# A change to a kernel

A Trainium2 kernel in Tile for eight cores. Each change is traced through the code before it is run; then its result is given, and at the end why.

## The inputs

From the reference program:

~~~python
D_MODEL = 1024
BATCH = 1
SEQ = 256
DEPTH = 4
CHUNK = 64
Q_BLOCK = 128
N_MIXERS = 3
RMS_EPS = 1e-6
NEG_INF = -1e30
SB_HEADS = 16
SB_HEAD_DIM = 64
MLA_HEADS = 16
MLA_NOPE = 64
MLA_ROPE = 32
MLA_V = 64
MLA_Q_RANK = 384
MLA_KV_RANK = 256
ROPE_THETA = 10000.0
SWA_Q_HEADS = 16
SWA_KV_HEADS = 4
SWA_HEAD_DIM = 64
SWA_WINDOW = 128
SWA_WINDOW_CHUNKS = SWA_WINDOW // CHUNK
SWA_KEYS = SWA_WINDOW_CHUNKS * CHUNK
REL_BUCKETS = 32
REL_MAX_DIST = 128
FFN_HIDDEN = -(-8 * D_MODEL // (3 * 256)) * 256
N_SB = (DEPTH + 2) // 3
N_MLA = (DEPTH + 1) // 3
N_SWA = DEPTH // 3
kernel_name = 'interleaved_stickbreak_mla_swa_sink_trunk'
_drawn_inputs = setup_float32
def setup_float32(seed: int = 0) -> dict:
    key = jax.random.key(0)
    ks = iter(jax.random.split(key, 32))
    def w(shape, fan_in):
        return jax.random.normal(next(ks), shape, jnp.float32) * fan_in ** -0.5
    def gain(shape):
        return 1.0 + 0.02 * jax.random.normal(next(ks), shape, jnp.float32)
    def small(shape, s=0.02):
        return s * jax.random.normal(next(ks), shape, jnp.float32)
    D = D_MODEL
    swa_qkv_w = (SWA_Q_HEADS + 2 * SWA_KV_HEADS) * SWA_HEAD_DIM
    return {
        'x': jax.random.normal(next(ks), (BATCH, SEQ, D), jnp.float32),
        'attn_norm': gain((DEPTH, D)),
        'ffn_norm': gain((DEPTH, D)),
        'final_norm': gain((D,)),
        'rel_bias': small((REL_BUCKETS, SWA_Q_HEADS), 0.5),
        'sb_w_qkv': w((N_SB, D, 3 * SB_HEADS * SB_HEAD_DIM), D),
        'sb_w_o': w((N_SB, SB_HEADS * SB_HEAD_DIM, D), SB_HEADS * SB_HEAD_DIM),
        'mla_w_down': w((N_MLA, D, MLA_Q_RANK + MLA_KV_RANK + MLA_ROPE), D),
        'mla_q_norm': gain((N_MLA, MLA_Q_RANK)),
        'mla_kv_norm': gain((N_MLA, MLA_KV_RANK)),
        'mla_w_uq': w((N_MLA, MLA_Q_RANK, MLA_HEADS * (MLA_NOPE + MLA_ROPE)), MLA_Q_RANK),
        'mla_w_ukv': w((N_MLA, MLA_KV_RANK, MLA_HEADS * (MLA_NOPE + MLA_V)), MLA_KV_RANK),
        'mla_w_o': w((N_MLA, MLA_HEADS * MLA_V, D), MLA_HEADS * MLA_V),
        'swa_w_qkv': w((N_SWA, D, swa_qkv_w), D),
        'swa_b_qkv': small((N_SWA, swa_qkv_w)),
        'swa_sinks': small((N_SWA, SWA_Q_HEADS), 0.5),
        'swa_w_o': w((N_SWA, SWA_Q_HEADS * SWA_HEAD_DIM, D), SWA_Q_HEADS * SWA_HEAD_DIM),
        'swa_b_o': small((N_SWA, D)),
        'ffn_w_gate': w((DEPTH, D, FFN_HIDDEN), D),
        'ffn_w_up': w((DEPTH, D, FFN_HIDDEN), D),
        'ffn_w_down': w((DEPTH, FFN_HIDDEN, D), FFN_HIDDEN),
    }
def setup_float32(seed=0):
    import zlib
    import numpy as np
    out = dict(_drawn_inputs(seed))
    spreads = {}
    factors = {'final_norm': 9.047,
     'mla_q_norm': 8.0,
     'mla_kv_norm': 8.0,
     'swa_b_qkv': 21.956,
     'swa_sinks': 64.0,
     'swa_b_o': 22.312,
     'rel_bias': 6.766}
    for name, (base, spread) in spreads.items():
        noise = np.random.default_rng([zlib.crc32(name.encode()), seed]).standard_normal(out[name].shape)
        drawn = base * np.exp(spread * noise) if base else spread * noise
        out[name] = __import__('jax').numpy.asarray(drawn.astype(out[name].dtype))
    for name, factor in factors.items():
        out[name] = (out[name] * factor).astype(out[name].dtype)
    return out
def setup_inputs():
    return {k: jnp.asarray(v).astype(jnp.bfloat16) for k, v in setup_float32(0).items()}
~~~

## The kernel

This version passes the check below. Parts that the changes do not touch are left out, as marked.

~~~python
import contextlib
import math
from collections import deque
import numpy as np
import ml_dtypes
import concourse.bass as bass
from concourse import mybir
BF = mybir.dt.bfloat16
F32 = mybir.dt.float32
HF = mybir.dt.float16
ACT = mybir.ActivationFunctionType
ALU = mybir.AluOpType
AX = mybir.AxisListType
ALL8 = ("core_a", "core_b", "hbm")
NEG = -1e30
GROUPS = [list(range(8))]
def input_shard_spec():
    return {
        "ffn_norm": (None, ALL8),
        "final_norm": (ALL8,),
        "rel_bias": (None, ALL8),
        "sb_w_o": (None, None, ALL8),
# ... lines 23 to 32 left out
def _t5_bucket(rel):
    nb, max_exact = 16, 8
    n = np.abs(rel)
    n_safe = np.maximum(n, 1).astype(np.float32)
    large = max_exact + (np.log(n_safe / max_exact) / math.log(128 / max_exact) * (nb - max_exact)).astype(np.int32)
    large = np.minimum(large, nb - 1)
    return np.where(rel > 0, nb, 0) + np.where(n < max_exact, n, large)
# ... lines 40 to 66 left out
def kernel(tc, ins, outs):
    nc = tc.nc
    with contextlib.ExitStack() as es:
        _Kernel(tc, ins, outs, es).build()
class _Event:
    time = None
class _Proc:
    def __init__(self, gen, clock):
        self.gen, self.clock, self.req, self.t = gen, clock, None, clock
class _Engine:
    def __init__(self, plan, eng, name):
        self.plan, self.eng, self.name = plan, eng, name
    def __getattr__(self, fn):
        call = getattr(self.eng, fn)
        def issue(*args, **kw):
            inst = call(*args, **kw)
            out = kw.get("out", args[0] if args else None)
            n = 1
            for d in list(out.shape)[1:]:
                n *= d
            if self.name == "PE":
                us = max(25, n * 0.53) / 1000
                if fn == "matmul" and args[1].dtype == F32:
                    us *= 4
            elif self.name == "DVE":
                us = (100 + n) / 960
            elif self.name == "ACT":
                us = (130 + n) / 1400
            else:
                us = 0.1
            self.plan.op(self.name, us, inst)
            return inst
        return issue
LAT = {"PE": 0.2, "DVE": 0.14, "ACT": 0.16, "POOL": 0.1, "SP": 0.1}
class _Kernel:
    def op(self, eng, us, inst):
        p = self.cur
        s = max(p.t + (LAT[p.eng] if p.eng not in (None, eng) else 0.0), self.free[eng])
        p.t = self.free[eng] = s + us
        p.eng = eng
        if eng in ("DVE", "ACT"):
            self.anchors.append((p.t, inst))
    def spawn(self, gen):
        p = _Proc(gen, self.cur.t + LAT[self.cur.eng] if self.cur is not None and self.cur.eng else 0.0)
        self.procs.append(p)
        self.step(p, p.clock)
    def step(self, p, now):
        prev, self.cur = getattr(self, "cur", None), p
        p.t, p.eng = now, None
        try:
            p.req = next(p.gen)
        except StopIteration:
            p.req = None
            self.procs.remove(p)
        if p.eng is not None:
            p.clock = max(p.t + LAT[p.eng], getattr(p, "arrive", 0.0))
        else:
            p.clock = max(p.clock, now)
        self.cur = prev
    def start_of(self, p):
        r = p.req
        if isinstance(r, _Event):
            return None if r.time is None else max(p.clock, r.time)
        if callable(r):
            return max(p.clock, r())
        return max(p.clock, self.free[r])
    def run(self):
        while self.procs:
            c = [(x, i) for i, x in enumerate(map(self.start_of, self.procs)) if x is not None]
            assert c, [p.req for p in self.procs]
            now, i = min(c)
            self.step(self.procs[i], now)
    def __init__(self, tc, ins, outs, es):
        self.tc, self.nc, self.ins, self.out = tc, tc.nc, ins, outs[0]
        nc = tc.nc
        self.free = {e: 0.0 for e in ("PE", "DVE", "ACT", "POOL", "SP", "DMA")}
        self.procs, self.anchors, self.cur = [], [], None
        self.vec, self.act = _Engine(self, nc.vector, "DVE"), _Engine(self, nc.scalar, "ACT")
        self.pe = _Engine(self, nc.tensor, "PE")
        self.mm = self.pe.matmul
        self.loaded = {}
        cb_np, cf_np = _constants()
        self.cb_d = nc.inline_tensor(cb_np, name="cb_const")
        self.cf_d = nc.inline_tensor(cf_np, name="cf_const")
        self.W = es.enter_context(tc.sbuf_pool(name="wts", bufs=1))
        self.C = es.enter_context(tc.sbuf_pool(name="cst", bufs=1))
        self.G = es.enter_context(tc.sbuf_pool(name="gat", bufs=1))
        self.S = es.enter_context(tc.sbuf_pool(name="act", bufs=2))
        self.S1 = es.enter_context(tc.sbuf_pool(name="act1", bufs=1))
        self.P = es.enter_context(tc.psum_pool(name="ps", bufs=4))
        self.D = es.enter_context(tc.tile_pool(name="dram", bufs=1, space=bass.MemoryType.DRAM))
        es.enter_context(tc.manual_schedule())
        self.es = es
        self.st = [dict(), dict()]
        self.queue = deque()
        self.w = {}
    def ld(self, tile_ap, src):
        return self.nc.sync.dma_start(out=tile_ap, in_=src)
    def add(self, us, name, fn):
        self.queue.append((us, name, fn))
    def load_ev(self, name):
        return self.loaded.setdefault(name, _Event())
    def loader(self):
        lead = 0.5
        while self.queue:
            yield lambda: max(self.free["DMA"] - lead, self.free["SP"])
            now = self.cur.t
            us, name, fn = self.queue.popleft()
            insts = fn()
            if not isinstance(insts, (list, tuple)):
                insts = [insts]
            after = None
            for t, inst in reversed(self.anchors[-400:]):
                if t <= now and (after is None or t > after[0]):
                    after = (t, inst)
            if after is not None:
                self.tc.add_manual_dep(
                    insts[0].ins, after[1].ins.name,
                    mybir.DependencyInfo(mybir.DependencyClass.Sync, mybir.DependencyReason.DATA), reason="paced load")
            self.cur.eng = "SP"
            self.free["SP"] = now + 0.1
            self.cur.t = now + 0.1
            self.free["DMA"] = max(now + 1.0, self.free["DMA"]) + us
            if not any(n == name for _, n, _ in self.queue):
                self.load_ev(name).time = self.free["DMA"] + 0.9
    def plan_loads(self):
        W, C, ins, w, ld, add = self.W, self.C, self.ins, self.w, self.ld, self.add
        pid, kv = self.pid, self.pid // 2
        def tile(name, pool, shape, dt=BF, tag=None):
            if name not in w:
                w[name] = pool.tile(shape, dt, name=tag or name)
            return w[name]
        def qkv(j):
            name = f"qkv{j}"
            for s in (1, 0, 2):
                add(1.5, name, lambda s=s: ld(tile(name, W, [128, 8, 384], tag="sbqkv")[:, :, s * 128:(s + 1) * 128],
                    ins["sb_w_qkv"][j, :, bass.ds(pid * 128 + s * 1024, 128)].rearrange("(k p) c -> p k c", p=128)))
        def wo(l, src):
            for h in range(2):
                add(0.73, f"wo{l}", lambda h=h: ld(tile(f"wo{l}", W, [128, 8, 128])[:, h * 4:h * 4 + 4, :],
                    src[h * 512:h * 512 + 512, :].rearrange("(k p) c -> p k c", p=128)))
        def gu(l):
            for hk in range(2):
                for nm in ("gate", "up"):
                    add(1.0, f"gu{l}", lambda hk=hk, nm=nm: ld(tile(f"{nm}{l}", W, [128, 8, 352], tag=f"{nm}{l % 3}")[:, hk * 4:hk * 4 + 4, :],
                        ins[f"ffn_w_{nm}"][l, hk * 512:hk * 512 + 512, :].rearrange("(k p) c -> p k c", p=128)))
        def dn(l):
            v = ins["ffn_w_down"][l]
            for u in range(2):
                add(0.73, f"dn{l}", lambda u=u: ld(tile(f"wd{l}", W, [128, 2, 1024], tag=f"wd{l % 3}")[:, u, :], v[u * 128:u * 128 + 128, :]))
            add(0.55, f"dn{l}", lambda: ld(tile(f"wt{l}", W, [96, 1024], tag=f"wt{l % 3}")[:], v[256:352, :]))
        def small(us, name, key, pool, shape, dt, sub, src):
            add(us, name, lambda: ld(sub(tile(key, pool, shape, dt)), src))
        qkv(0)
        small(0.36, "own", "xin", C, [128, 2, 128], BF, lambda a: a[:], ins["x"][0, :, bass.ds(pid * 128, 128)].rearrange("(a p) c -> p a c", p=128))
        G9 = [128, 9]
        small(0.22, "own", "gains", C, G9, BF, lambda a: a[:, 0:4], ins["attn_norm"][:, bass.ds(pid * 128, 128)].rearrange("l p -> p l"))
        small(0.22, "own", "gains", C, G9, BF, lambda a: a[:, 4:8], ins["ffn_norm"][:, :].rearrange("l p -> p l"))
        small(0.06, "own", "gains", C, G9, BF, lambda a: a[:, 8:9], ins["final_norm"][:].rearrange("(p o) -> p o", o=1))
        wo(0, ins["sb_w_o"][0])
        gu(0)
        dn(0)
        nb = self.cb_d.shape[1]
        small(0.7, "cst", "cb2", C, [128, nb - 512], BF, lambda a: a[:], self.cb_d[:, 512:nb])
        small(0.4, "mw", "wukv", W, [128, 2, 256], BF, lambda a: a[:], ins["mla_w_ukv"][0].rearrange("(k p) c -> p k c", p=128))
        for k in range(3):
            small(0.3, "mw", "wuq", W, [128, 3, 2, 128], BF, lambda a, k=k: a[:, k, :, 0:96],
                  ins["mla_w_uq"][0, k * 128:(k + 1) * 128, :].rearrange("p (h c) -> p h c", h=2))
        small(0.1, "mw", "mg", C, [128, 5], BF, lambda a: a[:, 0:3], ins["mla_q_norm"][0].rearrange("(k p) -> p k", p=128))
        small(0.1, "mw", "mg", C, [128, 5], BF, lambda a: a[:, 3:5], ins["mla_kv_norm"][0].rearrange("(k p) -> p k", p=128))
        small(0.75, "mw", "cf", C, [128, 512], F32, lambda a: a[:], self.cf_d[:, :])
        for hk in range(4):
            add(0.96, "wdn", lambda hk=hk: ld(tile("wdn", W, [128, 8, 672])[:, hk * 2:hk * 2 + 2, :],
                ins["mla_w_down"][0, hk * 256:hk * 256 + 256, :].rearrange("(k p) c -> p k c", p=128)))
        wo(1, ins["mla_w_o"][0])
        gu(1)
        dn(1)
        bqkv = ins["swa_b_qkv"]
        C3 = [128, 3]
        small(0.05, "sws", "bsw", C, C3, BF, lambda a: a[:, 0:1], bqkv[0, bass.ds(pid * 128, 128)].rearrange("(p o) -> p o", o=1))
        small(0.05, "sws", "bsw", C, C3, BF, lambda a: a[0:64, 1:2], bqkv[0, bass.ds(kv * 64 + 1024, 64)].rearrange("(p o) -> p o", o=1))
        small(0.05, "sws", "bsw", C, C3, BF, lambda a: a[64:128, 1:2], bqkv[0, bass.ds(kv * 64 + 1024, 64)].rearrange("(p o) -> p o", o=1))
        small(0.05, "sws", "bsw", C, C3, BF, lambda a: a[:, 2:3], ins["swa_b_o"][:, :].rearrange("o p -> p o"))
        small(0.05, "sws", "bv", C, [128, 64], BF, lambda a: a[:], bqkv[0, bass.ds(kv * 64 + 1280, 64)].partition_broadcast(128))
        small(0.05, "sws", "snk", C, [128, 2], BF, lambda a: a[:], ins["swa_sinks"][0].partition_broadcast(128))
        small(0.05, "sws", "relb", C, [32, 2], BF, lambda a: a[:], ins["rel_bias"][:, :])
        WS = [128, 8, 256]
        qs = ins["swa_w_qkv"]
        for c0, n, src, us in ((128, 64, kv * 64 + 1024, 0.73), (192, 64, kv * 64 + 1280, 0.73), (0, 128, pid * 128, 1.46)):
            small(us, "wsw", "wsw", W, WS, BF, lambda a, c0=c0, n=n: a[:, :, c0:c0 + n],
                  qs[0, :, bass.ds(src, n)].rearrange("(k p) c -> p k c", p=128))
        wo(2, ins["swa_w_o"][0])
        gu(2)
        dn(2)
        qkv(1)
        wo(3, ins["sb_w_o"][1])
        gu(3)
        small(0.1, "gfin", "gfin", C, [128, 128], BF, lambda a: a[:], ins["final_norm"][:].partition_broadcast(128))
        dn(3)
    def bcast(self, dst, src, pat="R p f -> S p R f", kind="repeat", us=0.75):
        s = next(self.semi)
        inc = self.cc.remote_dma_broadcast_einops(dst[:], src, remote_sem=s, **{kind: pat})
        self.cc.wait_inc(s, inc, acquire=[dst[:]])
        self.op("POOL", 0.1, None)
        p = self.cur
        self.free["DMA"] = max(p.t + 0.4, self.free["DMA"]) + us
        p.arrive = self.free["DMA"] + 0.3
    def ps(self, t):
        return self.P.tile([128, 512], F32, name=f"ps{t}")
    def stats(self, k, t, src, ev, gcol):
        S, s = self.S, self.st[t]
        xr = S.tile([128, 128], F32, name=f"xr{t}")
        yield "DVE"
        self.vec.tensor_tensor(out=xr[:], in0=src, in1=s["x"][:], op=ALU.add)
        s["x"] = xr
        yield "ACT"
        sq = S.tile([128, 128], BF, name=f"sq{t}")
        self.act.activation(sq[:], xr[:], ACT.Square)
        yield "PE"
        pt = self.ps(t)
        self.mm(pt[0:1, 0:128], self.onec[:, 0:1], sq[:], start=True, stop=True)
        yield "DVE"
        row = S.tile([1, 128], F32, name=f"row{t}")
        self.vec.tensor_copy(row[:], pt[0:1, 0:128])
        yield "POOL"
        self.bcast(self.RW[k][t], row[:], "R p f -> S (R p) f", us=0.02)
        if gcol is not None:
            self.spawn(self.gained(t, gcol))
        yield "PE"
        pt = self.ps(t)
        rw = self.RW[k][t]
        self.mm(pt[:, 0:128], self.ones8[:, 0:128], rw[:], start=True, stop=True)
        self.mm(pt[:, 128:129], rw[:], self.ones8[:, 0:1], start=True, stop=True)
        yield "ACT"
        ln = S.tile([128, 129], F32, name=f"ln{t}")
        self.act.activation(ln[:], pt[:, 0:129], ACT.Ln, scale=1.0 / 1024, bias=self.eps[:])
        r = S.tile([128, 129], F32, name=f"r{k}{t}")
        self.act.activation(r[:], ln[:], ACT.Exp, scale=-0.5)
        s["r"] = r
        self.done(ev)
    def gained(self, t, col):
        yield "DVE"
        xg = self.S.tile([128, 128], F32, name=f"xgr{t}")
        self.vec.tensor_scalar(xg[:], self.st[t]["x"][:], col, None, op0=ALU.mult)
        self.st[t]["xg"] = xg
    def done(self, ev):
        ev.time = self.cur.t + LAT[self.cur.eng]
    def gain(self, l, k):
        return self.gf[:, k * 4 + l:k * 4 + l + 1]
    def start(self):
        nc, C, ins = self.nc, self.C, self.ins
        nc.scalar.preload_act_table_set("natural_log_exp_and_others")
        cb = C.tile([128, 512], BF, name="cb")
        self.ld(cb[:, 0:128], self.cb_d[:, 0:128])
        xn = [C.tile([128, 1024], BF, name=f"xn{t}") for t in range(2)]
        for t in range(2):
            self.ld(xn[t][:], ins["x"][0, t * 128:t * 128 + 128, :])
        g0 = C.tile([128, 8], BF, name="g0")
        nc.scalar.dma_start(out=g0[:], in_=ins["attn_norm"][0].rearrange("(k p) -> p k", p=128))
        nc.scalar.dma_start(out=cb[:, 128:512], in_=self.cb_d[:, 128:512])
        pid = nc.sync.partition_id()
        self.pid = pid
        self.ident, self.sbmask, self.tri, self.full8 = [cb[:, i * 128:(i + 1) * 128] for i in range(4)]
        self.free["DMA"] = 4.0
        self.free["ACT"] = 1.4
        self.free["SP"] = 1.5
        self.plan_loads()
        self.ones8 = C.tile([8, 129], F32, name="ones8")
        onef = C.tile([128, 128], F32, name="onef")
        self.onec = C.tile([128, 128], BF, name="onec")
        self.eps = C.tile([128, 1], F32, name="eps")
        for tl, val in ((self.eps, 1e-6), (onef, 1.0), (self.ones8, 1.0), (self.onec, 1.0)):
            nc.vector.memset(tl[:], val)
        G = self.G
        self.XG = [[G.tile([128, 8, 128], HF, name=f"xg{k}{t}") for t in range(2)] for k in range(2)]
        self.RW = [[G.tile([8, 128], F32, name=f"rw{k}{t}") for t in range(2)] for k in range(2)]
        self.OG = [G.tile([128, 8, 128], HF, name=f"og{t}") for t in range(2)]
        self.DG = [G.tile([128, 8, 128], HF, name=f"dg{t}") for t in range(2)]
        self.FG = [G.tile([128, 8, 65], F32, name=f"fg{t}") for t in range(2)]
        self.X0 = [C.tile([128, 8, 128], HF, name=f"x0{t}") for t in range(2)]
        self.Qz = [C.tile([128, 2, 128], HF, name=f"qz{t}") for t in range(2)]
        self.Vz = [[C.tile([128, 384], HF, name=f"vz{k}{t}") for t in range(2)] for k in range(2)]
        self.KR = [C.tile([128, 128], F32, name=f"kr{t}") for t in range(2)]
        for t in range(2):
            nc.gpsimd.memset(self.Qz[t][:], 0.0)
            nc.gpsimd.memset(self.KR[t][:], 1.0)
            for k in range(2):
                nc.gpsimd.memset(self.Vz[k][t][:], 0.0)
        shared = [a[:] for k in self.XG for a in k] + [a[:] for k in self.RW for a in k] + [a[:] for a in self.OG]
        shared += [a[:] for a in self.DG] + [a[:] for a in self.FG]
        self.cc = self.es.enter_context(self.tc.collective(replica_groups=GROUPS, shared_outs=shared, sems=60))
        self.semi = iter(self.cc.sems)
        self.identh = C.tile([128, 128], HF, name="identh")
        self.identf = C.tile([128, 128], F32, name="identf")
        self.g0f = C.tile([128, 8], F32, name="g0f")
        self.gf = C.tile([128, 9], F32, name="gf")
        self.xn, self.onef, self.g0 = xn, onef, g0
        self.rev = [[[_Event(), _Event()] for t in range(2)] for l in range(4)]
        self.kvev = [[_Event(), _Event()] for l in range(4)]
        self.ownev = [_Event(), _Event()]
        self.prepev = [_Event() for _ in range(4)]
        nc.vector.tensor_copy(self.identf[:], self.ident)
    def init_x(self, t):
        S, xn = self.S, self.xn
        self.cur.clock = 3.5 + t
        self.spawn(self.init_r(t))
        yield "PE"
        pt = self.P.tile([128, 8, 128], BF, name=f"ps{t}")
        for k in range(8):
            self.pe.transpose(pt[:, k, :], xn[t][:, k * 128:(k + 1) * 128], self.ident)
        if t == 0:
            yield "DVE"
            self.vec.tensor_copy(self.g0f[:], self.g0[:])
        yield "DVE"
        x0 = self.X0[t]
        for a, b in ((0, 3), (3, 5)):
            self.vec.tensor_tensor(out=x0[:, a:b, :], in0=pt[:, a:b, :],
                                   in1=self.g0f[:, a:b].unsqueeze(2).to_broadcast([128, b - a, 128]), op=ALU.mult)
        self.cur.t -= 0.7
        for k in range(5, 8):
            self.act.activation(x0[:, k, :], pt[:, k, :], ACT.Copy, scale=self.g0f[:, k:k + 1])
    def init_r(self, t):
        S, C = self.S, self.C
        self.cur.clock = 3.2 + t
        yield "ACT"
        junk = self.S1.tile([128, 1024], BF, name="junk")
        ssq = C.tile([128, 1], F32, name=f"ssq{t}")
        self.act.activation(junk[:], self.xn[t][:], ACT.Square, accum_out=ssq[:])
        yield "ACT"
        ln = C.tile([128, 1], F32, name=f"ln0{t}")
        self.act.activation(ln[:], ssq[:], ACT.Ln, scale=1.0 / 1024, bias=self.eps[:])
        r = self.S.tile([128, 129], F32, name=f"r0{t}")
        self.act.activation(r[:, 128:129], ln[:], ACT.Exp, scale=-0.5)
        yield "DVE"
        dg = C.tile([128, 128], F32, name=f"dg0{t}")
        self.vec.tensor_scalar(dg[:], self.identf[:], r[:, 128:129], None, op0=ALU.mult)
        yield "PE"
        pr = self.ps(t)
        self.mm(pr[:, 0:128], self.onef[:], dg[:], start=True, stop=True)
        yield "ACT"
        self.act.copy(r[:, 0:128], pr[:, 0:128])
        self.st[t]["r"] = r
        self.done(self.rev[0][0][t])
    def own_x(self):
        yield self.load_ev("own")
        yield "DVE"
        self.vec.tensor_copy(self.gf[:], self.w["gains"][:])
        self.vec.tensor_copy(self.identh[:], self.ident)
        for t in range(2):
            yield "PE"
            px = self.P.tile([128, 128], BF, name=f"ps{t}")
            self.pe.transpose(px[:], self.w["xin"][:, t, :], self.ident)
            yield "ACT"
            xr = self.S.tile([128, 128], F32, name=f"xr{t}")
            self.act.copy(xr[:], px[:])
            self.st[t]["x"] = xr
            yield from self.gained(t, self.gain(0, 1))
            self.done(self.ownev[t])
    def acc(self, out, w, x, start=True, stop=True):
        for r in range(8):
            self.mm(out, w(r), x(r), start=(start and r == 0), stop=(stop and r == 7), skip_group_check=True)
    def vout(self, vz):
        return vz[:].rearrange("p (h c) -> p h c", h=2)[:, :, 0:64]
    def send_o(self, t, po):
        yield "ACT"
        om = self.S.tile([128, 128], HF, name=f"om{t}")
        self.act.copy(om[:], po[:, 0:128])
        yield "POOL"
        self.bcast(self.OG[t], om[:])
    def softmax_av(self, t, pl, n, vts, sink):
        S, mm, vec, act = self.S1, self.mm, self.vec, self.act
        nk = n // 128
        yield "DVE"
        nm = S.tile([128, 2], F32, name=f"nm{t}")
        vec.tensor_reduce(nm[:], pl, AX.X, ALU.max, negate=True)
        self.free["DVE"] += n * 2 / 960
        self.cur.t = self.free["DVE"]
        if sink is not None:
            vec.tensor_tensor(out=nm[:], in0=nm[:], in1=sink[:], op=ALU.min)
        yield "ACT"
        sm = S.tile([128, 2], F32, name=f"sm{t}")
        p = S.tile([128, 2, 256], HF, name=f"p{t}")
        for h in range(2):
            act.activation(p[:, h, 0:n], pl[:, h, :], ACT.Exp, bias=nm[:, h:h + 1], accum_out=sm[:, h:h + 1])
        if sink is not None:
            d = S.tile([128, 2], F32, name=f"sd{t}")
            vec.tensor_tensor(out=d[:], in0=nm[:], in1=sink[:], op=ALU.subtract)
            self.cur.eng = "ACT"
            se = S.tile([128, 2], F32, name=f"se{t}")
            act.activation(se[:], d[:], ACT.Exp)
        yield "DVE"
        if sink is not None:
            vec.tensor_tensor(out=sm[:], in0=sm[:], in1=se[:], op=ALU.add)
        ri = S.tile([128, 2], F32, name=f"ri{t}")
        vec.reciprocal(ri[:], sm[:])
        pn = S.tile([128, 2, 256], HF, name=f"pn{t}")
# ... lines 463 to 465 left out
        pt = self.P.tile([128, 2, 2, 128], HF, name=f"ps{t}")
        pT = S.tile([128, 2, 2, 128], HF, name=f"pT{t}")
        for h in range(2):
            for kt in range(nk):
                self.pe.transpose(pt[:, h, kt, :], pn[:, h, kt * 128:(kt + 1) * 128], self.identh[:])
        yield "DVE"
        vec.tensor_copy(pT[:, 0, 0:nk, :], pt[:, 0, 0:nk, :])
        self.cur.t -= 0.3
        act.copy(pT[:, 1, 0:nk, :], pt[:, 1, 0:nk, :])
        yield "PE"
        po = self.ps(t)
        for h in range(2):
            for kt in range(nk):
                mm(po[:, 0:128], vts[kt][:, h * 128:(h + 1) * 128], pT[:, h, kt, :],
                   start=(h == 0 and kt == 0), stop=(h == 1 and kt == nk - 1))
        yield from self.send_o(t, po)
    def sb(self, l, t):
        S, mm, vec, act = self.S1, self.mm, self.vec, self.act
        yield self.load_ev(f"qkv{l // 3}")
        w = self.w[f"qkv{l // 3}"]
        x = self.X0[t] if l == 0 else self.XG[0][t]
        yield "PE"
        pq = self.ps(t)
# ... lines 489 to 495 left out
        kT = S.tile([128, 128], HF, name=f"kT{t}")
        self.kts[t] = kT
        Qz = self.Qz[t]
        vec.tensor_tensor(out=kT[:], in0=pq[:, 128:256], in1=ra[:, 0:128], op=ALU.mult)
        vec.tensor_tensor(out=Qz[0:64, 0, :], in0=pq[0:64, 0:128], in1=ra[0:64, 0:128], op=ALU.mult)
        vec.tensor_tensor(out=Qz[64:128, 1, :], in0=pq[64:128, 0:128], in1=ra[64:128, 0:128], op=ALU.mult)
        vz = self.Vz[l // 3]
        vev = _Event()
        self.spawn(self.sb_v(l, t, x, w, ra, vz[t], vev))
        q2 = Qz[:].rearrange("p h q -> p (h q)")
        zs, sps, evs = [None, None], [None, None], [None, None]
        def zpart(kt, ev):
            diag = kt == t
            yield "PE"
            z = self.ps(t)
            zs[kt] = z
            mm(z[:, 0:256], self.kts[kt][:], q2, start=True, stop=not diag)
            if diag:
                mm(z[:, 0:256].rearrange("p (h q) -> p h q", h=2), self.ident,
                   self.sbmask.unsqueeze(1).to_broadcast([128, 2, 128]), start=False, stop=True)
            yield "DVE"
            vec.tensor_scalar(z[:, 0:256], z[:, 0:256], 320.0, None, op0=ALU.min)
            yield "ACT"
            e = S.tile([128, 256], F32, name=f"e{t}")
            act.activation(e[:], z[:, 0:256], ACT.Exp, scale=0.125)
            yield "ACT"
            sp = S.tile([128, 256], HF, name=f"sp{t}{kt}")
            act.activation(sp[:], e[:], ACT.Ln, bias=1.0)
            sps[kt] = sp
            self.done(ev)
        if t == 1:
            yield self.kvev[l][0]
        for kt in range(t, -1, -1):
            evs[kt] = _Event()
            self.spawn(zpart(kt, evs[kt]))
        att = [None, None]
        po = None
        for kt in range(t, -1, -1):
            yield evs[kt]
            yield "PE"
            z = zs[kt]
            mm(z[:, 0:256], self.tri, sps[kt][:], start=False, stop=(kt == t), skip_group_check=True)
            if kt != t:
                mm(z[:, 0:256], self.full8, sps[t][:], start=False, stop=True, skip_group_check=True)
            yield "ACT"
            a = S.tile([128, 2, 128], HF, name=f"att{t}{kt}")
            att[kt] = a
            act.activation(a[:].rearrange("p h q -> p (h q)"), z[:, 0:256], ACT.Exp, scale=0.125)
        yield vev
        yield "PE"
        po = self.ps(t)
        for kt in range(t, -1, -1):
            for h in range(2):
                mm(po[:, 0:128], vz[kt][:, h * 128:(h + 1) * 128], att[kt][:, h, :],
                   start=(kt == t and h == 0), stop=(kt == 0 and h == 1))
        yield from self.send_o(t, po)
    def sb_v(self, l, t, x, w, ra, vz, ev):
        yield "PE"
        pv = self.ps(t)
        self.acc(pv[:, 0:128], lambda r: x[:, r, :], lambda r: w[:, r, 256:384])
        yield "ACT"
        self.act.activation(self.vout(vz), pv[:, 0:128].rearrange("p (h c) -> p h c", h=2), ACT.Copy, scale=ra[:, 128:129])
        self.done(ev)
        self.done(self.kvev[l][t])
    def mla_prep(self):
        w, vec = self.w, self.vec
        for n in ("cst", "mw"):
            yield self.load_ev(n)
        cb2 = w["cb2"]
        self.mlam, self.swam_a, self.swam_b, self.sel, self.onehot = [
            cb2[:, a:a + n] for a, n in ((0, 64), (64, 128), (192, 256), (448, 64), (512, 384))]
        yield "DVE"
        self.mgf = self.C.tile([128, 5], F32, name="mgf")
        vec.tensor_copy(self.mgf[:], w["mg"][:])
        wuq = w["wuq"]
        vec.tensor_scalar(wuq[:, :, :, 96:112], wuq[:, :, :, 80:96], -1.0, None, op0=ALU.mult)
        vec.tensor_copy(wuq[:, :, :, 112:128], wuq[:, :, :, 64:80])
        yield self.load_ev("wdn")
        wdn = w["wdn"]
        wrp = self.W.tile([128, 8, 64], BF, name="wrp")
        yield "DVE"
        vec.tensor_copy(wrp[:, :, 0:32], wdn[:, :, 640:672])
        yield "DVE"
        vec.tensor_scalar(wrp[:, :, 32:48], wdn[:, :, 656:672], -1.0, None, op0=ALU.mult)
        vec.tensor_copy(wrp[:, :, 48:64], wdn[:, :, 640:656])
        self.wrp = wrp
        self.mkT = [None, None]
        self.done(self.prepev[1])
    def mla(self, l, t):
        S, mm, w, vec, act = self.S1, self.mm, self.w, self.vec, self.act
        yield self.prepev[1]
        x = self.XG[0][t]
        wdn, wuq, wukv, cf = w["wdn"], w["wuq"], w["wukv"], w["cf"]
        d = S.tile([128, 5, 128], HF, name=f"md{t}")
        sq = S.tile([128, 5, 128], BF, name=f"msq{t}")
        ms = S.tile([128, 257], F32, name=f"ms{t}")
        ln = S.tile([128, 257], F32, name=f"mln{t}")
# ... lines 593 to 595 left out
        def latent(m):
            pd = self.ps(t)
            self.acc(pd[:, 0:128], lambda r: wdn[:, r, m * 128:(m + 1) * 128], lambda r: x[:, r, :])
            self.spawn(latent2(m, pd))
        def latent2(m, pd):
            yield "ACT"
            act.activation(sq[:, m, :], pd[:, 0:128], ACT.Square)
            yield rev
            yield "DVE"
            vec.scalar_tensor_tensor(d[:, m, :], pd[:, 0:128], self.mgf[:, m:m + 1], self.st[t]["r"][:, 0:128], op0=ALU.mult, op1=ALU.mult)
            self.done(evs[m])
# ... lines 607 to 613 left out
        r2 = S.tile([128, 129], F32, name=f"r2{t}")
        vec.tensor_tensor(out=r2[:], in0=ra[:], in1=ra[:], op=ALU.mult)
        kr = S.tile([128, 128], HF, name=f"krope{t}")
        kev, kvn, kdone = _Event(), _Event(), _Event()
        KR = self.KR[t]
        rc = S.tile([128, 1], F32, name=f"mrc{t}")
        def rope():
            yield "PE"
            pr = self.ps(t)
            self.acc(pr[64:128, 0:128], lambda r: self.wrp[:, r, :], lambda r: x[:, r, :])
            yield "DVE"
            csr = S.tile([128, 128], F32, name=f"csr{t}")
            vec.tensor_tensor(out=csr[64:128, :], in0=cf[64:128, 256 + t * 128:256 + t * 128 + 128], in1=ra[64:128, 0:128], op=ALU.mult)
            yield "DVE"
            vec.tensor_tensor(out=kr[64:128, :], in0=pr[64:128, 0:128], in1=csr[64:128, :], op=ALU.mult)
            self.done(kev)
# ... lines 630 to 645 left out
        def kpart():
# ... lines 647 to 658 left out
            kT = S.tile([128, 2, 128], HF, name=f"mk{t}")
# ... lines 660 to 686 left out
        vec.tensor_tensor(out=ms[:, 129:257], in0=pq[:, 256:384], in1=r2[:, 0:128], op=ALU.mult)
# ... lines 688 to 690 left out
        rq = S.tile([128, 128], F32, name=f"mrq{t}")
        act.activation(rq[:], ln[:, 129:257], ACT.Exp, scale=-0.5)
        yield "DVE"
        csq = S.tile([128, 128], F32, name=f"csq{t}")
        vec.tensor_tensor(out=csq[:], in0=cf[:, t * 128:t * 128 + 128], in1=rq[:], op=ALU.mult)
        q = S.tile([128, 2, 128], HF, name=f"mq{t}")
        vec.tensor_tensor(out=q[:], in0=pq[:, 0:256].rearrange("p (h c) -> p h c", h=2),
                          in1=csq[:].unsqueeze(1).to_broadcast([128, 2, 128]), op=ALU.mult)
# ... lines 699 to 710 left out
    def swa_prep(self):
        nc, w, C, mm, vec = self.nc, self.w, self.C, self.mm, self.vec
        yield self.load_ev("sws")
        yield self.prepev[1]
        yield "DVE"
        bsw = w["bsw"]
        bq = C.tile([128, 3], F32, name="bq")
        vec.tensor_copy(bq[:, 1:3], bsw[:, 1:3])
        vec.tensor_scalar(bq[:, 0:1], bsw[:, 0:1], 0.125, None, op0=ALU.mult)
        nsk = C.tile([128, 2], F32, name="nsk")
        vec.tensor_scalar(nsk[:], w["snk"][:], -1.0, None, op0=ALU.mult)
        tb = C.tile([128, 2, 384], BF, name="tb")
        scr = [self.D.tile([128, 384], BF, name=f"scr{h}") for h in range(2)]
        ba = C.tile([128, 2, 128], BF, name="ba")
        bb = C.tile([128, 2, 256], BF, name="bb")
        for h in range(2):
            yield "PE"
            pb = self.ps(h)
            mm(pb[:, 0:384], w["relb"][:, h:h + 1].to_broadcast([32, 128]), self.onehot[0:32, :], start=True, stop=True)
            yield "DVE"
            vec.tensor_copy(tb[:, h, :], pb[:, 0:384])
        for h in range(2):
            yield "SP"
            nc.sync.dma_start(out=scr[h][:, :], in_=tb[:, h, :])
            self.op("SP", 0.1, None)
        self.cur.arrive = self.cur.t + 3.0
        for h in range(2):
            flat = scr[h][:, :].rearrange("a b -> (a b)")
            def skew(c, n):
                v = flat[c:c + 127 * 383 + n]
                return bass.AP(v.tensor, v.offset, [[383, 128], [1, n]])
            yield "SP"
            nc.sync.dma_start(out=ba[:, h, :], in_=skew(255, 128))
            nc.sync.dma_start(out=bb[:, h, :], in_=skew(127, 256))
            self.op("SP", 0.2, None)
        self.cur.arrive = self.cur.t + 3.0
        for h in range(2):
            yield "DVE"
            vec.tensor_tensor(out=ba[:, h, :], in0=ba[:, h, :], in1=self.swam_a, op=ALU.add)
            yield "DVE"
            vec.tensor_tensor(out=bb[:, h, :], in0=bb[:, h, :], in1=self.swam_b, op=ALU.add)
        self.bq, self.nsk, self.bias = bq, nsk, [ba, bb]
        self.skT = [None, None]
        self.done(self.prepev[2])
    def swa(self, l, t):
        S, mm, vec = self.S1, self.mm, self.vec
# ... lines 757 to 769 left out
        def vpart():
            yield "PE"
            pv = self.ps(t)
            self.acc(pv[:, 0:64], lambda r: x[:, r, :], lambda r: w[:, r, 192:256])
            yield "DVE"
            for h in range(2):
                vec.scalar_tensor_tensor(vz[:, h * 192:h * 192 + 64], pv[:, 0:64], ra[:, 128:129], self.w["bv"][:], op0=ALU.mult, op1=ALU.add)
            self.done(vev)
            self.done(self.kvev[l][t])
        yield "DVE"
        qk = S.tile([128, 2, 128], F32, name=f"sqk{t}")
        vec.tensor_tensor(out=qk[:], in0=pq[:, 0:256].rearrange("p (h c) -> p h c", h=2),
                          in1=ra[:, 0:128].unsqueeze(1).to_broadcast([128, 2, 128]), op=ALU.mult)
        kT = S.tile([128, 128], HF, name=f"skT{t}")
# ... lines 784 to 801 left out
    def oproj(self, l, t):
        S, vec = self.S, self.vec
# ... lines 804 to 806 left out
        pt = self.ps(t)
# ... lines 808 to 812 left out
        msg = S.tile([128, 128], HF, name=f"msg{t}")
        src = pt[:, 0:128]
        if l == 2:
            yb = self.S1.tile([128, 128], F32, name=f"yb{t}")
# ... lines 817 to 822 left out
    def last_xt(self, t):
        yield self.rev[3][1][t]
        yield "PE"
        px = self.ps(t)
        self.pe.transpose(px[:, 0:128], self.st[t]["x"][:], self.identf[:])
        yield "ACT"
        xt = self.S.tile([128, 128], F32, name=f"xt{t}")
        self.act.copy(xt[:], px[:, 0:128])
        self.st[t]["xt"] = xt
    def ffn(self, l, t):
        S, mm, w, vec, act = self.S1, self.mm, self.w, self.vec, self.act
# ... lines 834 to 839 left out
        def hidden(pt, K, nu, ev, hd):
            yield rev
            ra = self.st[t]["r"]
            N = nu * 128
            rb = ra[0:K, 0:128].unsqueeze(1).to_broadcast([K, nu, 128])
            def v(a):
                return a.rearrange("p (u c) -> p u c", u=nu)
            f = {n: S.tile([128, N], F32, name=f"{n}{t}{nu}") for n in ("gp", "ge", "gr")}
            yield "DVE"
            vec.tensor_tensor(out=v(f["gp"][0:K]), in0=v(pt[0:K, 0:N]), in1=rb, op=ALU.mult)
            vec.tensor_scalar(f["ge"][0:K], f["gp"][0:K], -41.0, None, op0=ALU.max)
            def up():
                yield "DVE"
                vec.tensor_tensor(out=v(f["gr"][0:K]), in0=v(f["gp"][0:K]), in1=rb, op=ALU.mult)
                yield "DVE"
                vec.tensor_tensor(out=f["gr"][0:K], in0=pt[0:K, N:2 * N], in1=f["gr"][0:K], op=ALU.mult)
                self.done(uev)
# ... lines 857 to 869 left out
        for j, (cols, K, nu) in enumerate(((0, 128, 2), (256, 96, 1))):
            pt = self.ps(t)
            h = S.tile([128, nu * 128], HF, name=f"hd{t}{nu}")
# ... lines 873 to 880 left out
        wd, wt = w[f"wd{l}"], w[f"wt{l}"]
        pd = [self.ps(t) for _ in range(2)]
        last = l == 3
        dm = S.tile([128, 8, 128], HF, name=f"dm{t}")
        dv = dm[:].rearrange("p s f -> p (s f)")
        for u in range(3):
            K = 128 if u < 2 else 96
# ... lines 888 to 890 left out
            for b in range(2):
                yield "PE"
                if last:
                    mm(pd[b][:], hh, ww[:, b * 512:(b + 1) * 512], start=(u == 0), stop=(u == 2))
                else:
                    for j in range(4):
                        c = (b * 4 + j) * 128
                        mm(pd[b][:, j * 128:(j + 1) * 128], ww[:, c:c + 128], hh, start=(u == 0 and j == 0), stop=(u == 2),
                           skip_group_check=True)
                if u == 2 and b == 0:
                    aev = _Event()
                    def evac():
                        yield "ACT"
                        act.copy(dv[:, 0:512], pd[0][:])
                        self.done(aev)
                    self.spawn(evac())
        yield "DVE"
        vec.tensor_copy(dv[:, 512:1024], pd[1][:])
# ... lines 909 to 911 left out
        yield "PE"
        pt = self.ps(t)
        s = self.st[t]
        dg = self.DG[t]
        self.acc(pt[:, 0:128], lambda r: self.identh[:], lambda r: dg[:, r, :])
        if not last:
            yield "DVE"
            msg = self.S.tile([128, 128], HF, name=f"msg{t}")
            vec.scalar_tensor_tensor(msg[:], pt[:, 0:128], self.gain(l + 1, 0), s["xg"][:], op0=ALU.mult, op1=ALU.add)
            self.spawn(self.stats(0, t, pt[:, 0:128], self.rev[l + 1][0][t], self.gain(l + 1, 1)))
            yield "POOL"
            self.bcast(self.XG[0][t], msg[:])
# ... lines 924 to 926 left out
        FG = self.FG[t]
        xf = S.tile([128, 128], F32, name=f"xf{t}")
        vec.tensor_tensor(out=xf[:], in0=pt[:, 0:128], in1=s["xt"][:], op=ALU.add)
        msg = S.tile([128, 65], F32, name=f"fm{t}")
        junk = S.tile([128, 128], F32, name=f"jk{t}")
        vec.tensor_tensor(out=msg[:, 0:64].bitcast(BF), in0=xf[:], in1=w["gfin"][:], op=ALU.mult)
        self.cur.t -= 0.24
        act.activation(junk[:], xf[:], ACT.Square, accum_out=msg[:, 64:65])
        yield "POOL"
        self.bcast(FG, msg[:])
        yield "DVE"
        ssum = S.tile([128, 1], F32, name=f"fs{t}")
        vec.tensor_reduce(ssum[:], FG[:, :, 64], AX.X, ALU.add)
        yield "ACT"
        ln = S.tile([128, 1], F32, name=f"fl{t}")
        act.activation(ln[:], ssum[:], ACT.Ln, scale=1.0 / 1024, bias=self.eps[:])
        rf = S.tile([128, 1], F32, name=f"fr{t}")
        act.activation(rf[:], ln[:], ACT.Exp, scale=-0.5)
        res = S.tile([128, 8, 128], BF, name=f"res{t}")
        yield "DVE"
        for hh, fn in ((0, vec), (1, act)):
            src = FG[:, hh * 4:hh * 4 + 4, 0:64].bitcast(BF)
            if hh == 0:
                vec.tensor_scalar(res[:, 0:4, :], src, rf[:], None, op0=ALU.mult)
            else:
                act.activation(res[:, 4:8, :], src, ACT.Copy, scale=rf[:])
            self.nc.sync.dma_start(out=self.out[0, t * 128:(t + 1) * 128, hh * 512:hh * 512 + 512],
                                   in_=res[:, hh * 4:hh * 4 + 4, :].rearrange("p a b -> p (a b)"))
    def half(self, t):
        yield from self.init_x(t)
        attn = [self.sb, self.mla, self.swa, self.sb]
        for l in range(4):
            yield from attn[l](l, t)
            yield from self.oproj(l, t)
            yield from self.ffn(l, t)
    def build(self):
        self.start()
        for g in (self.half(0), self.half(1), self.own_x(), self.mla_prep(), self.swa_prep(), self.loader()):
            self.spawn(g)
        self.run()
        assert not self.queue
~~~

## The check

Each version is built for the chip and then run in the instruction-level simulator with its race detector on. The run must end, and the outputs must be finite and agree with the reference within bounds. A version can fail by a data race, a semaphore race, a deadlock, NaN or inf, wrong values, a read of memory that it has not written, or a refusal by the build. The simulator fills memory that was never written with NaN and refuses most reads of bytes that still belong to an earlier tile. Tile gives a tile its slot at its first write; tiles of one tag take their slots in the order in which the code first writes them, while other ready work may be reordered; a deadlock over slots is found when the kernel is built.

## Change 1, to the kernel above

~~~diff
--- before.py
+++ after.py
@@ -71,8 +71,8 @@
 class _Event:
     time = None
 class _Proc:
-    def __init__(self, gen, clock):
-        self.gen, self.clock, self.req, self.t = gen, clock, None, clock
+    def __init__(self, gen, clock, late):
+        self.gen, self.clock, self.req, self.t, self.late = gen, clock, None, clock, late
 class _Engine:
     def __init__(self, plan, eng, name):
         self.plan, self.eng, self.name = plan, eng, name
@@ -106,8 +106,9 @@
         p.eng = eng
         if eng in ("DVE", "ACT"):
             self.anchors.append((p.t, inst))
-    def spawn(self, gen):
-        p = _Proc(gen, self.cur.t + LAT[self.cur.eng] if self.cur is not None and self.cur.eng else 0.0)
+    def spawn(self, gen, late=None):
+        c = self.cur
+        p = _Proc(gen, 0.0 if c is None else c.t + LAT[c.eng] if c.eng else c.t, c.late if late is None else late)
         self.procs.append(p)
         self.step(p, p.clock)
     def step(self, p, now):
@@ -119,7 +120,8 @@
             p.req = None
             self.procs.remove(p)
         if p.eng is not None:
-            p.clock = max(p.t + LAT[p.eng], getattr(p, "arrive", 0.0))
+            lat = 0.0 if p.req == p.eng == "PE" else LAT[p.eng]
+            p.clock = max(p.t + lat, getattr(p, "arrive", 0.0))
         else:
             p.clock = max(p.clock, now)
         self.cur = prev
@@ -132,9 +134,9 @@
         return max(p.clock, self.free[r])
     def run(self):
         while self.procs:
-            c = [(x, i) for i, x in enumerate(map(self.start_of, self.procs)) if x is not None]
+            c = [(x + p.late, i, x) for i, p in enumerate(self.procs) if (x := self.start_of(p)) is not None]
             assert c, [p.req for p in self.procs]
-            now, i = min(c)
+            _, i, now = min(c)
             self.step(self.procs[i], now)
     def __init__(self, tc, ins, outs, es):
         self.tc, self.nc, self.ins, self.out = tc, tc.nc, ins, outs[0]
@@ -167,9 +169,11 @@
     def load_ev(self, name):
         return self.loaded.setdefault(name, _Event())
     def loader(self):
-        lead = 0.5
+        lead = 0.7
         while self.queue:
-            yield lambda: max(self.free["DMA"] - lead, self.free["SP"])
+            first = self.queue[0][1] in ("qkv0", "own", "wo0", "gu0")
+            if not first:
+                yield lambda: max(self.free["DMA"] - lead, self.free["SP"])
             now = self.cur.t
             us, name, fn = self.queue.popleft()
             insts = fn()
@@ -179,7 +183,7 @@
             for t, inst in reversed(self.anchors[-400:]):
                 if t <= now and (after is None or t > after[0]):
                     after = (t, inst)
-            if after is not None:
+            if after is not None and not first:
                 self.tc.add_manual_dep(
                     insts[0].ins, after[1].ins.name,
                     mybir.DependencyInfo(mybir.DependencyClass.Sync, mybir.DependencyReason.DATA), reason="paced load")
@@ -199,21 +203,24 @@
         def qkv(j):
             name = f"qkv{j}"
             for s in (1, 0, 2):
-                add(1.5, name, lambda s=s: ld(tile(name, W, [128, 8, 384], tag="sbqkv")[:, :, s * 128:(s + 1) * 128],
-                    ins["sb_w_qkv"][j, :, bass.ds(pid * 128 + s * 1024, 128)].rearrange("(k p) c -> p k c", p=128)))
+                for h in range(2):
+                    add(0.75, name, lambda s=s, h=h: ld(tile(name, W, [128, 8, 384], tag="sbqkv")[:, h * 4:h * 4 + 4, s * 128:(s + 1) * 128],
+                        ins["sb_w_qkv"][j, h * 512:h * 512 + 512, bass.ds(pid * 128 + s * 1024, 128)].rearrange("(k p) c -> p k c", p=128)))
         def wo(l, src):
             for h in range(2):
                 add(0.73, f"wo{l}", lambda h=h: ld(tile(f"wo{l}", W, [128, 8, 128])[:, h * 4:h * 4 + 4, :],
                     src[h * 512:h * 512 + 512, :].rearrange("(k p) c -> p k c", p=128)))
         def gu(l):
-            for hk in range(2):
-                for nm in ("gate", "up"):
-                    add(1.0, f"gu{l}", lambda hk=hk, nm=nm: ld(tile(f"{nm}{l}", W, [128, 8, 352], tag=f"{nm}{l % 3}")[:, hk * 4:hk * 4 + 4, :],
-                        ins[f"ffn_w_{nm}"][l, hk * 512:hk * 512 + 512, :].rearrange("(k p) c -> p k c", p=128)))
+            for nm in ("gate", "up"):
+                for hk in range(4):
+                    add(0.53, f"gu{l}", lambda hk=hk, nm=nm: ld(tile(f"{nm}{l}", W, [128, 8, 352], tag=f"{nm}{l % 3}")[:, hk * 2:hk * 2 + 2, :],
+                        ins[f"ffn_w_{nm}"][l, hk * 256:hk * 256 + 256, :].rearrange("(k p) c -> p k c", p=128)))
         def dn(l):
             v = ins["ffn_w_down"][l]
             for u in range(2):
-                add(0.73, f"dn{l}", lambda u=u: ld(tile(f"wd{l}", W, [128, 2, 1024], tag=f"wd{l % 3}")[:, u, :], v[u * 128:u * 128 + 128, :]))
+                for c in (0, 512):
+                    add(0.39, f"dn{l}", lambda u=u, c=c: ld(tile(f"wd{l}", W, [128, 2, 1024], tag=f"wd{l % 3}")[:, u, c:c + 512],
+                        v[u * 128:u * 128 + 128, c:c + 512]))
             add(0.55, f"dn{l}", lambda: ld(tile(f"wt{l}", W, [96, 1024], tag=f"wt{l % 3}")[:], v[256:352, :]))
         def small(us, name, key, pool, shape, dt, sub, src):
             add(us, name, lambda: ld(sub(tile(key, pool, shape, dt)), src))
@@ -235,9 +242,8 @@
         small(0.1, "mw", "mg", C, [128, 5], BF, lambda a: a[:, 0:3], ins["mla_q_norm"][0].rearrange("(k p) -> p k", p=128))
         small(0.1, "mw", "mg", C, [128, 5], BF, lambda a: a[:, 3:5], ins["mla_kv_norm"][0].rearrange("(k p) -> p k", p=128))
         small(0.75, "mw", "cf", C, [128, 512], F32, lambda a: a[:], self.cf_d[:, :])
-        for hk in range(4):
-            add(0.96, "wdn", lambda hk=hk: ld(tile("wdn", W, [128, 8, 672])[:, hk * 2:hk * 2 + 2, :],
-                ins["mla_w_down"][0, hk * 256:hk * 256 + 256, :].rearrange("(k p) c -> p k c", p=128)))
+        for k in range(8):
+            add(0.5, "wdn", lambda k=k: ld(tile("wdn", W, [128, 8, 672])[:, k, :], ins["mla_w_down"][0, k * 128:k * 128 + 128, :]))
         wo(1, ins["mla_w_o"][0])
         gu(1)
         dn(1)
@@ -286,8 +292,9 @@
         pt = self.ps(t)
         self.mm(pt[0:1, 0:128], self.onec[:, 0:1], sq[:], start=True, stop=True)
         yield "DVE"
-        row = S.tile([1, 128], F32, name=f"row{t}")
-        self.vec.tensor_copy(row[:], pt[0:1, 0:128])
+        row = S.tile([1, 256], BF, name=f"row{t}")
+        self.vec.tensor_copy(row[:, 0:128], pt[0:1, 0:128])
+        self.vec.tensor_tensor(out=row[:, 128:256], in0=pt[0:1, 0:128], in1=row[:, 0:128], op=ALU.subtract)
         yield "POOL"
         self.bcast(self.RW[k][t], row[:], "R p f -> S (R p) f", us=0.02)
         if gcol is not None:
@@ -295,13 +302,18 @@
         yield "PE"
         pt = self.ps(t)
         rw = self.RW[k][t]
-        self.mm(pt[:, 0:128], self.ones8[:, 0:128], rw[:], start=True, stop=True)
-        self.mm(pt[:, 128:129], rw[:], self.ones8[:, 0:1], start=True, stop=True)
+        nr = 129 if k == 0 else 128
+        for hl in range(2):
+            self.mm(pt[:, 0:128], self.ones8[:, 0:128], rw[:, hl * 128:hl * 128 + 128], start=(hl == 0), stop=(hl == 1))
+        if k == 0:
+            for hl in range(2):
+                self.mm(pt[:, 128:129], rw[:, hl * 128:hl * 128 + 128], self.ones8[:, 0:1], start=(hl == 0), stop=(hl == 1))
         yield "ACT"
         ln = S.tile([128, 129], F32, name=f"ln{t}")
-        self.act.activation(ln[:], pt[:, 0:129], ACT.Ln, scale=1.0 / 1024, bias=self.eps[:])
+        self.act.activation(ln[:, 0:nr], pt[:, 0:nr], ACT.Ln, scale=1.0 / 1024, bias=self.eps[:])
+        yield "ACT"
         r = S.tile([128, 129], F32, name=f"r{k}{t}")
-        self.act.activation(r[:], ln[:], ACT.Exp, scale=-0.5)
+        self.act.activation(r[:, 0:nr], ln[:, 0:nr], ACT.Exp, scale=-0.5)
         s["r"] = r
         self.done(ev)
     def gained(self, t, col):
@@ -331,7 +343,7 @@
         self.free["ACT"] = 1.4
         self.free["SP"] = 1.5
         self.plan_loads()
-        self.ones8 = C.tile([8, 129], F32, name="ones8")
+        self.ones8 = C.tile([8, 129], BF, name="ones8")
         onef = C.tile([128, 128], F32, name="onef")
         self.onec = C.tile([128, 128], BF, name="onec")
         self.eps = C.tile([128, 1], F32, name="eps")
@@ -339,7 +351,7 @@
             nc.vector.memset(tl[:], val)
         G = self.G
         self.XG = [[G.tile([128, 8, 128], HF, name=f"xg{k}{t}") for t in range(2)] for k in range(2)]
-        self.RW = [[G.tile([8, 128], F32, name=f"rw{k}{t}") for t in range(2)] for k in range(2)]
+        self.RW = [[G.tile([8, 256], BF, name=f"rw{k}{t}") for t in range(2)] for k in range(2)]
         self.OG = [G.tile([128, 8, 128], HF, name=f"og{t}") for t in range(2)]
         self.DG = [G.tile([128, 8, 128], HF, name=f"dg{t}") for t in range(2)]
         self.FG = [G.tile([128, 8, 65], F32, name=f"fg{t}") for t in range(2)]
@@ -368,7 +380,7 @@
         nc.vector.tensor_copy(self.identf[:], self.ident)
     def init_x(self, t):
         S, xn = self.S, self.xn
-        self.cur.clock = 3.5 + t
+        self.cur.clock = 3.9 + 1.5 * t
         self.spawn(self.init_r(t))
         yield "PE"
         pt = self.P.tile([128, 8, 128], BF, name=f"ps{t}")
@@ -387,7 +399,7 @@
             self.act.activation(x0[:, k, :], pt[:, k, :], ACT.Copy, scale=self.g0f[:, k:k + 1])
     def init_r(self, t):
         S, C = self.S, self.C
-        self.cur.clock = 3.2 + t
+        self.cur.clock = 3.8 + 1.5 * t
         yield "ACT"
         junk = self.S1.tile([128, 1024], BF, name="junk")
         ssq = C.tile([128, 1], F32, name=f"ssq{t}")
@@ -516,7 +528,7 @@
             yield "DVE"
             vec.tensor_scalar(z[:, 0:256], z[:, 0:256], 320.0, None, op0=ALU.min)
             yield "ACT"
-            e = S.tile([128, 256], F32, name=f"e{t}")
+            e = S.tile([128, 256], F32, name=f"e{t}{kt}")
             act.activation(e[:], z[:, 0:256], ACT.Exp, scale=0.125)
             yield "ACT"
             sp = S.tile([128, 256], HF, name=f"sp{t}{kt}")
@@ -961,7 +973,8 @@
             yield from self.ffn(l, t)
     def build(self):
         self.start()
-        for g in (self.half(0), self.half(1), self.own_x(), self.mla_prep(), self.swa_prep(), self.loader()):
-            self.spawn(g)
+        for g, late in ((self.half(0), 0.0), (self.half(1), 0.25), (self.own_x(), 0.3), (self.mla_prep(), 0.4),
+                        (self.swa_prep(), 0.4), (self.loader(), 0.0)):
+            self.spawn(g, late)
         self.run()
         assert not self.queue
~~~

### Trace

**Step 1. The diff, hunk by hunk.**
- `_Proc` gains `late`. `spawn` takes `late`, and the child's clock changes when the parent has issued nothing.
- `step` drops the self-latency for `p.req == p.eng == "PE"`. `run` sorts by `x + p.late`.
- `loader`: `lead` becomes 0.7; items named `qkv0`, `own`, `wo0`, `gu0` skip the yield and the manual dependency.
- `qkv`, `gu`, `dn` and `wdn` are cut into smaller DMAs with the same tile tags.
- `stats`: `row` becomes [1, 256] BF, `RW` [8, 256] BF, `ones8` BF; one or two pairs of matmuls into one bank; `ln` and `r` use `nr` columns; one extra `yield "ACT"`.
- `init_x` and `init_r` clocks move. `e` is tagged `e{t}{kt}`. `build` passes `late`.

**Step 2. Python paths of the scheduler.** Does any process lack `late`, or does the tuple unpack wrongly? `build` passes a number for each root, and `0.0` is not `None`. Inner spawns run with `self.cur` set and take `c.late`. From `build()`, `self.cur` is `None`, so the clock is 0.0. The tuples are `(x + late, i, x)`; `_, i, now = min(c)` recovers the index and the unshifted time. `init_x` at time 0 spawns `init_r` with `c.eng` None, so the child gets `c.t` = 0.0 and then sets its own 3.8. Sound.

**Step 3. Loader by hand.** The queue starts with 6 `qkv0`, 4 `own`, 2 `wo0` and 8 `gu0` items. All 20 are issued inside the loader's first step, with `now` 0.0, 0.1, 0.2 and so on. Item 21 is `dn0`: `first` is False and the lambda is yielded. On resumption `first` is still False, so pacing and the manual dependency apply. Could a consumer precede a load in code order? Consumers wait on `load_ev(name)`, whose `time` is set only at `if not any(n == name for _, n, _ in self.queue)`, after the last piece is issued. No early reader exists.

The dropped dependency was named `"paced load"`. These 20 DMAs write tiles that are the first of their tags in W and C, so no old reader needed ordering.

**Step 4. Indices of the split loads.** `qkv`: h = 0 writes k 0..3 from rows 0..511, h = 1 writes k 4..7 from rows 512..1023, for s = 1, 0, 2; all [128, 8, 384] bytes are covered. `gu`: hk = 0 gives k 0..1 from rows 0..255, hk = 3 gives k 6..7 from rows 768..1023. `dn`: for u = 0, 1 columns 0..511 and 512..1023, plus `wt`. `wdn`: k = 0..7, one [128, 672] block each. Lambda defaults bind `s`, `h`, `hk`, `nm`, `u`, `c`, `k`. No byte is left unwritten.

**Step 5. The bf16 row.** `tensor_copy` rounds the PSUM sum to bf16 in `row[:, 0:128]`; the subtract reads one PSUM input and one SBUF input, which is legal for the Vector engine, and writes the remainder to `row[:, 128:256]`. The second instruction reads what the first wrote on the same engine; Tile tracks that read-after-write and emits the wait. High plus low keeps roughly 16 bits of the sum of squares, with its arithmetic in fp32. The row is 512 bytes as before, and the pattern `"R p f -> S (R p) f"` still fills 8 partitions of `RW`, now 256 wide.

**Step 6. The accumulating matmuls.** Operands are bf16 on both sides with K = 8, so no dtypes are mixed. For columns 0..127: hl = 0 with start, hl = 1 without, so the high and low sums add. For k = 0, column 128 then gets `start=True`. The Trainium skill (PSUM page) states that a start clears the bits of the whole bank and not its data. The first group has already finished with `stop`, so its values stay; hl = 1 then finds column 128's bit set by hl = 0 and adds. The result is right.

**Step 7. Column 128 when k = 1.** `nr` is 128, so `r[:, 128]` is unwritten in that tile. Who reads column 128? `sb_v` and `swa`'s `vpart` use `ra[:, 128:129]`, and `mla` squares all of `ra`; these are attention consumers of k = 0. The printed k = 1 consumer in `ffn` is `ra[0:K, 0:128]`. Parts of `sb`, `mla`, `swa` and `ffn` are left out. On the printed lines there is no NaN read.

**Step 8. Reuse of `RW` between cores.** Can a remote core overwrite `RW[0][t]` early? Its next row follows a `DG` exchange, which follows every core's `OG` send. In `sb` that send follows the use of `r`, hence Ln, hence all matmuls reading `RW`; for the other layers the same chain runs through `ra`. The k = 1 reads all feed Ln for 0..127 and then the hidden layer, before `DG`. The extra matmuls sit before Ln, so this order covers them.

**Step 9. PSUM slots under the new order.** Each `ps{t}` tag has four slots. With zero latency a process's next `"PE"` start equals `free["PE"]`, tying with a waiting `stats` process, and the lower index (the half) wins. Could tiles held for `rev` fill the slots before `stats` writes its own? In `sb`, one `pq` is held before `ra` is used; after that z1, z0 and pv need three. In `ffn`, two hidden tiles plus one for `stats` make three; later one hidden tile, two `pd` and `last_xt`'s tile make four, and all fit. In `mla`, each `latent` holds a `pd` until `yield rev`, and there are five values of m. How many are issued before `rev` is in the lines left out (607 to 613), so this stays an open risk, not a finding.

**Step 10. State passed without events.** `s["xg"]` comes from `gained`, spawned after the row broadcast and used a whole exchange later. `s["xt"]` comes from `last_xt`; PE has gaps while the hidden layer runs on DVE and during the `DG` broadcast, so it is set before the final add. `g0f` is written by half 0 from 3.9, and half 1 starts at 5.4 plus 0.25. The order holds.

**Step 11. Tags and space.** `e{t}{kt}` adds one live [128, 256] F32 tag, 1 KiB per partition; growth is small. It also frees the second `e` from waiting for the first Ln. The `ln` tile written by one ACT step is read by the next, with two buffers; the added yield only lets other ACT work come between.

**Step 12. Weighing.** No fault is established on the printed lines. The riskiest new access is the pair of `RW` matmuls in one bank, closed by the `start=(hl == 0), stop=(hl == 1)` ordering. The remaining doubt is a slot deadlock in `mla` caused by the tie rule. The forecast is that the version passes.

Verdict before the run: it passes the check (chance of passing: 73 in 100).

### Result

The version passed the check.

## Why change 1 passed

A near version deadlocked:

~~~text
concourse.bass_interp.DeadlockException: Deadlock detected!
Tile e1_2262 (needed by I-2263, InstActivation from kernel.py::82) is waiting for a slot of tag 'e1' (without tag= or offset=, a tile's tag is its name) of pool 'act1' (bufs=1); all of that tag's slots are held by e1_2260.
If the tiles on a line above must be live at the same time, raise bufs= for their tag or give some of them another tag.
Core 0, ins I-2265, InstActivation from kernel.py::82 deadlocked waiting for instruction I-2263, InstActivation from kernel.py::82 to start in instruction I-2265
[cut]
~~~

From that version to this one:

~~~diff
--- before.py
+++ after.py
@@ -529,5 +529,5 @@
             vec.tensor_scalar(z[:, 0:256], z[:, 0:256], 320.0, None, op0=ALU.min)
             yield "ACT"
-            e = S.tile([128, 256], F32, name=f"e{t}")
+            e = S.tile([128, 256], F32, name=f"e{t}{kt}")
             act.activation(e[:], z[:, 0:256], ACT.Exp, scale=0.125)
             yield "ACT"
~~~

The easiest place to break is `zpart` in `sb`. For t = 1 two copies run, kt = 1 and kt = 0, and each splits its Exp and its Ln with `yield "ACT"`, so the planner may emit Exp, Exp, Ln, Ln. The kernel is under `tc.manual_schedule()`, and `e` comes from pool `act1` with `bufs=1`. `name=f"e{t}{kt}"` gives the two copies tags `e11` and `e10`, so both can be live.

The near version has `name=f"e{t}"`. Its message shows the result: `e1_2262`, needed by I-2263, waits for the only slot of `e1`, held by `e1_2260`; I-2265 waits for I-2263 to start. I-2265 is likely the Ln that would release `e1_2260`, queued on ScalarE behind the second Exp. Under `tc.manual_schedule()` ScalarE issues its instructions in the order in which the kernel wrote them, so the cycle cannot break. The deciding rule, one slot per tag at `bufs=1`, comes from the message and the code.

The old kernel also used `e{t}`. What protected it was, likely, its planned times: the first Ln was placed before the second Exp. The printed code promises no such order. The `sp` tile was already named by `kt`.

On a chip. No chip run of this version is shown, and a pass in the simulator leaves that open.

The trace in hindsight. The forecast was right, but the closing weighing missed the main risk. Step 11 met the deciding line and read it only as space and as freeing "the second `e` from waiting for the first Ln"; with Exp, Exp, Ln, Ln and one slot, that wait never ends. Step 12 named the `RW` matmuls as riskiest.

Step 10 is false at "5.4 plus 0.25": `late` enters only the sort key, and `self.step` receives the unshifted `now`, so half 1 may start from 5.4, as step 2 itself found.

Steps 7 and 9 rested partly on left-out lines of `ffn` and `mla`. The pass settles, for this checker, the `mla` slot doubt and any NaN from column 128. The recounts in steps 3, 4 and 5 hold.

To carry over. When a change alters the planned order of a manually scheduled kernel, check each tile in a `bufs=1` pool that concurrent generators create under one tag: if a yield separates its write from its last read, the second write can be queued ahead of the read that frees the slot.
